# A change to a kernel

A Trainium2 kernel in raw Bass. Each change is traced through the code before it is run; then its result is given, and at the end why.

## The inputs

From the reference program:

~~~python
D_MODEL = 1024
BATCH = 1
SEQ = 1024
DEPTH = 2
N_MIXERS = 2
N_MLA = (DEPTH + 1) // 2
N_LRU = DEPTH // 2
MLA_HEADS = 8
QK_NOPE_DIM = 128
QK_ROPE_DIM = 64
V_HEAD_DIM = 128
Q_LORA_RANK = 384
KV_LORA_RANK = 256
ROPE_THETA = 10000.0
Q_BLOCK = 128
ATTN_SCALE = 1.0 / math.sqrt(QK_NOPE_DIM + QK_ROPE_DIM)
LRU_WIDTH = D_MODEL
LRU_BLOCKS = 8
LRU_BLOCK_SIZE = LRU_WIDTH // LRU_BLOCKS
CONV_WIDTH = 4
LRU_C = 8.0
FFN_HIDDEN = 4 * D_MODEL
NORM_EPS = 1e-6
kernel_name = "hybrid_mla_rglru_sandwich_trunk"
_drawn_inputs = setup_inputs
def setup_inputs(seed: int = 0) -> dict:
    key = jax.random.key(seed)
    ks = jax.random.split(key, 24)
    f32 = jnp.float32
    def nrm(k, shape, fan_in):
        return jax.random.normal(k, shape, f32) * (fan_in ** -0.5)
    def gain(k, shape):
        return 1.0 + 0.05 * jax.random.normal(k, shape, f32)
    x = jax.random.normal(ks[0], (BATCH, SEQ, D_MODEL), f32)
    positions = jnp.broadcast_to(jnp.arange(SEQ, dtype=jnp.int32), (BATCH, SEQ))
    mla_in = Q_LORA_RANK + KV_LORA_RANK + QK_ROPE_DIM
    u = jax.random.uniform(ks[14], (N_LRU, LRU_WIDTH), f32, 0.9, 0.999)
    s0 = u ** (1.0 / LRU_C)
    lam = jnp.log(s0) - jnp.log1p(-s0)
    return {
        "x": x,
        "positions": positions,
        "mix_pre_norm": gain(ks[1], (DEPTH, D_MODEL)),
        "mix_post_norm": gain(ks[2], (DEPTH, D_MODEL)),
        "ffn_pre_norm": gain(ks[3], (DEPTH, D_MODEL)),
        "ffn_post_norm": gain(ks[4], (DEPTH, D_MODEL)),
        "mla_w_in": nrm(ks[5], (N_MLA, D_MODEL, mla_in), D_MODEL),
        "mla_q_norm": gain(ks[6], (N_MLA, Q_LORA_RANK)),
        "mla_kv_norm": gain(ks[7], (N_MLA, KV_LORA_RANK)),
        "mla_w_uq": nrm(ks[8], (N_MLA, Q_LORA_RANK, MLA_HEADS * (QK_NOPE_DIM + QK_ROPE_DIM)), Q_LORA_RANK),
        "mla_w_ukv": nrm(ks[9], (N_MLA, KV_LORA_RANK, MLA_HEADS * (QK_NOPE_DIM + V_HEAD_DIM)), KV_LORA_RANK),
        "mla_w_o": nrm(ks[10], (N_MLA, MLA_HEADS * V_HEAD_DIM, D_MODEL), MLA_HEADS * V_HEAD_DIM),
        "lru_w_in": nrm(ks[11], (N_LRU, D_MODEL, 2 * LRU_WIDTH), D_MODEL),
        "lru_conv_w": nrm(ks[12], (N_LRU, CONV_WIDTH, LRU_WIDTH), CONV_WIDTH),
        "lru_conv_b": 0.01 * jax.random.normal(ks[13], (N_LRU, LRU_WIDTH), f32),
        "lru_w_a": nrm(ks[15], (N_LRU, LRU_BLOCKS, LRU_BLOCK_SIZE, LRU_BLOCK_SIZE), LRU_BLOCK_SIZE),
        "lru_b_a": 0.01 * jax.random.normal(ks[16], (N_LRU, LRU_WIDTH), f32),
        "lru_w_x": nrm(ks[17], (N_LRU, LRU_BLOCKS, LRU_BLOCK_SIZE, LRU_BLOCK_SIZE), LRU_BLOCK_SIZE),
        "lru_b_x": 0.01 * jax.random.normal(ks[18], (N_LRU, LRU_WIDTH), f32),
        "lru_lambda": lam,
        "lru_w_out": nrm(ks[19], (N_LRU, LRU_WIDTH, D_MODEL), LRU_WIDTH),
        "ffn_w_up": nrm(ks[20], (DEPTH, D_MODEL, FFN_HIDDEN), D_MODEL),
        "ffn_w_down": nrm(ks[21], (DEPTH, FFN_HIDDEN, D_MODEL), FFN_HIDDEN),
    }
def setup_inputs(seed=0):
    import zlib
    import numpy as np
    out = dict(_drawn_inputs(seed))
    spreads = {}
    factors = {'lru_conv_b': 4.212, 'lru_b_a': 63.146, 'lru_b_x': 24.706}
    for name, (base, spread) in spreads.items():
        noise = np.random.default_rng([zlib.crc32(name.encode()), seed]).standard_normal(out[name].shape)
        drawn = base * np.exp(spread * noise) if base else spread * noise
        out[name] = __import__('jax').numpy.asarray(drawn.astype(out[name].dtype))
    for name, factor in factors.items():
        out[name] = (out[name] * factor).astype(out[name].dtype)
    return out
~~~

## The kernel

This version passes the check below. Parts that the changes do not touch are left out, as marked.

~~~python
from collections import namedtuple
from contextlib import ExitStack
import numpy as np
import concourse.bass as bass
from concourse import mybir
F32 = mybir.dt.float32
F32R = mybir.dt.float32r
BF16 = mybir.dt.bfloat16
I32 = mybir.dt.int32
ACT = mybir.ActivationFunctionType
ALU = mybir.AluOpType
AX = mybir.AxisListType
P = 128
D = 1024
SEQ = 1024
TB = SEQ // P
KT = D // P
HALF = 512
# ... lines 19 to 22 left out
QK, KK = QRANK // P, KVRANK // P
# ... lines 24 to 31 left out
FFN = 4 * D
FG = 4
MLP_GROUPS = FFN // P // FG
CONV = 4
CH = D // P
# ... lines 37 to 39 left out
KB = 1024
# ... lines 41 to 43 left out
AT_W = AT_RAW + 16 * KB
def inverse_frequencies():
    return (ROPE_THETA ** (-np.arange(0, ROPE, 2) / ROPE)).astype(np.float32)
def trunk(nc, x, positions, inv_freq, gains, qkv_gain, w_in_q, w_in_kv, w_heads, w_rope, w_o,
          w_rec, w_gate, w_ax, lru_vec, w_out, w_up, w_down, out):
    base = (nc.sbuf_base + 31) // 32 * 32
    def at(name, shape, dtype, offset):
        return nc.alloc_sbuf_tensor_at(name, [P, *shape], dtype, offset=base + offset)
    with ExitStack() as ctx:
        def sems(stage, *names):
            return namedtuple(stage, names)(*(ctx.enter_context(nc.semaphore(f"{stage}_{n}")) for n in names))
        xs = [nc.dram_tensor(f"x_after_{n}", (TB, P, D), F32, kind="Internal").ap() for n in range(3)]
        ps = ctx.enter_context(nc.psum_tensor("ps", [P, 8, HALF], F32))
# ... lines 57 to 61 left out
        junk = at("junk", [D], BF16, 2048)
        stat = at("stat", [6, 6, TB], F32, 4096)
# ... lines 64 to 68 left out
        stat1 = at("stat1", [3, 2 * TB], F32, 5856)
        hth = at("hth", [KT, SEQ], F32R, AT_HT)
# ... lines 71 to 77 stand in the diff
        def three_passes(pe, dst, wh, wl, xh, xl, first, last):
            pe.matmul(dst, wh, xh, start=first, stop=False)
            pe.matmul(dst, wh, xl, start=False, stop=False)
            return pe.matmul(dst, wl, xh, start=False, stop=last)
        E = sems("end", "x_in0", "x_in1", "gain_in", "y_ready", "ss_y", "var_y", "rstd_y", "scaled", "x_new", "ss_x", "var_x",
                 "rstd_x", "hn", "turned", "ht_hi", "ht_lo", "x_out0", "x_out1")
        def pre(n, k):
            return TB * n + k
        def post(n, k):
            return TB * (n - 1) + k
        def x_loaded(n, tb):
# ... lines 89 to 120 stand in the diff
                    act.wait_ge(copies, step + 1)
                    act.activation(rows[:, step, :], psf[:, step % 2 * D:step % 2 * D + D], ACT.Copy).then_inc(E.y_ready, 1)
                act.wait_ge(E.y_ready, post(n, step + 1))
                act.wait_ge(E.ss_x, pre(min(n, 3), max(0, step - 1)) if n < 4 else pre(3, TB))
                act.wait_ge(E.ss_y, post(n, step))
                act.activation(junk[:], rows[:, step, :], ACT.Square,
                               accum_out=stat[:, 0, n, step:step + 1]).then_inc(E.ss_y, 1)
            tb = step - 1
            if 0 <= tb < TB and n < 4:
                if n > 0:
                    act.wait_ge(E.x_new, post(n, tb + 1))
                else:
                    act.wait_ge(*x_loaded(n, tb))
# ... lines 134 to 140 stand in the diff
                act.wait_ge(E.turned, pre(n, tb + 1))
                src = psf[:, 2 * D + tb % 2 * D:3 * D + tb % 2 * D].rearrange("p (f t) -> p f t", f=KT)
                act.activation(hth[:, :, tb * P:(tb + 1) * P], src, ACT.Copy).then_inc(E.ht_hi, 1)
        def end_gpsimd(pool, n, step):
            if step < TB and n > 0:
                col = slice(step, step + 1)
                pool.wait_ge(E.ss_y, post(n, step + 1))
                pool.tensor_scalar(stat[:, 1, n, col], stat[:, 0, n, col], 1.0 / D, NORM_EPS, ALU.mult, ALU.add).then_inc(E.var_y, 1)
                pool.wait_ge(E.var_y, post(n, step + 1))
                pool.tensor_tensor(stat[:, 2, n, col], stat[:, 1, n, col], power[:], ALU.pow).then_inc(E.rstd_y, 1)
# ... lines 151 to 157 stand in the diff
                if n < 4:
                    pool.wait_ge(E.ss_x, pre(n, tb + 1))
                    pool.tensor_scalar(stat[:, 4, n, col], stat[:, 3, n, col], 1.0 / D, NORM_EPS, ALU.mult, ALU.add).then_inc(E.var_x, 1)
                    pool.wait_ge(E.var_x, pre(n, tb + 1))
                    pool.tensor_tensor(stat[:, 5, n, col], stat[:, 4, n, col], power[:], ALU.pow).then_inc(E.rstd_x, 1)
        def end_vector(dve, n, step):
            tb = step - 1
            if 0 <= tb < TB and n > 0:
                if tb == 0:
# ... lines 167 to 173 stand in the diff
                    dve.wait_ge(E.gain_in, gains_loaded(n))
                if n == 0:
                    dve.wait_ge(*x_loaded(n, tb))
# ... lines 177 to 184 stand in the diff
                src = psf[:, 2 * D + tb % 2 * D:3 * D + tb % 2 * D].rearrange("p (f t) -> p f t", f=KT)
                dst = slice(tb * P, (tb + 1) * P)
                dve.tensor_tensor(htl[:, :, dst], src, f32(hth[:, :, dst]), ALU.subtract).then_inc(E.ht_lo, 1)
        def end_tensor(pe, n, tb):
            if not 0 <= tb < TB or n == 4:
                return
            pe.wait_ge(E.hn, pre(n, tb + 1))
            if tb >= 2:
                pe.wait_ge(E.ht_lo, pre(n, tb - 1))
            for f in range(KT):
                col = 2 * D + tb % 2 * D + f * P
# ... lines 196 to 202 stand in the diff
        PROJ = {n: sems(f"proj{n}", "raw_in0", "raw_in1", "raw_in2", "raw_in3", "w_hi", "w_lo", "a_hi", "a_lo", "y_done")
                for n in (1, 3)}
        def proj_loads(sp, n, w, chunks):
            q = PROJ[n]
            for k in chunks:
                if k >= 4:
                    sp.wait_ge(q.w_lo, k - 3)
                sp.dma_start(raw[:, k % 4, :], w[k]).then_inc((q.raw_in0, q.raw_in1, q.raw_in2, q.raw_in3)[k % 4], 16)
# ... lines 211 to 227 left out
        def proj_tensor(pe, n):
            q = PROJ[n]
            for step in range(STEPS):
                if step < TB:
# ... lines 232 to 234 left out
                    for k in range(KT):
# ... lines 236 to 239 left out
                        for c in range(D // HALF):
                            dst = ps[:, tb % 2 * 2 + c, :]
                            cut = slice(c * HALF, (c + 1) * HALF)
                            mm = three_passes(pe, dst, hth[:, k, blk], htl[:, k, blk], wo_h[k][:, cut], wo_l[k][:, cut],
# ... lines 244 to 246 left out
        u_h = at("u_h", [FG, SEQ], F32R, AT_W)
        u_l = at("u_l", [FG, SEQ], F32R, AT_W + 16 * KB)
        dn_h = at("dn_h", [FG, D], F32R, AT_W + 32 * KB)
        dn_l = at("dn_l", [FG, D], F32R, AT_W + 48 * KB)
        up_h = [at(f"up_h{s}", [KT, P], F32R, AT_W + (72 - 8 * s) * KB) for s in range(2)]
        up_l = [at(f"up_l{s}", [KT, P], F32R, AT_W + (76 - 8 * s) * KB) for s in range(2)]
        relu = at("relu", [2, HALF], F32, AT_W + 80 * KB)
        squared = at("squared", [2, HALF], F32, AT_W + 84 * KB)
        MLP = {n: sems(f"mlp{n}", "raw_in0", "raw_in1", "raw_in2", "raw_in3", "w_hi", "w_lo", "up_done", "relu", "sq",
# ... lines 256 to 268 stand in the diff
            def load(src, row, slot, split_before):
                sp.wait_ge(q.w_lo, split_before)
                sp.dma_start(raw[:, slot, :], src[layer, row]).then_inc(ins[slot], 16)
            def group(g, last):
                rows_ = [sp.snap(g * FG + i) for i in range(2, FG + 2)] if not isinstance(g, int) else [g * FG + i for i in range(2, FG + 2)]
                load(w_up, rows_[0], 0, 8 * g + 1)
                load(w_down, rows_[0], 1, 8 * g + 2)
                load(w_up, rows_[1], 2, 8 * g + 3)
                load(w_down, rows_[1], 3, 8 * g + 4)
# ... lines 278 to 285 left out
        def mlp_chunk(n, g, kind, i):
            slot = SLOT[kind, i % FG]
            early = (kind, i) in (("down", 0), ("down", 1))
# ... lines 289 to 292 left out
        def mlp_first_up(n, i):
            return i, 16, up_h[i][:].rearrange("p a b -> p (a b)"), up_l[i][:].rearrange("p a b -> p (a b)")
        def split_hi(act, q, chunk):
            slot, arrived, hi, lo = chunk
            act.wait_ge((q.raw_in0, q.raw_in1, q.raw_in2, q.raw_in3)[slot], arrived)
            act.activation(hi, raw[:, slot, 0:hi.shape[1]], ACT.Copy).then_inc(q.w_hi, 1)
        def split_lo(dve, q, chunk, count):
            slot, arrived, hi, lo = chunk
            dve.wait_ge(q.w_hi, count)
# ... lines 302 to 310 stand in the diff
                    act.activation(relu[:, i % 2, :], ps[:, 4 + i % 4, :], ACT.Relu).then_inc(q.relu, 1)
                    act.wait_ge(q.relu, 8 * g + i + 1)
                    act.activation(u_h[:, ft, half * HALF:(half + 1) * HALF], relu[:, i % 2, :], ACT.Square).then_inc(q.u_hi, 1)
# ... lines 314 to 333 stand in the diff
                group(g, False)
                act.wait_ge(q.down_done, 8 * g + 8)
# ... lines 336 to 344 stand in the diff
                    dve.tensor_tensor(u_l[:, ft, cut], squared[:, i % 2, :], f32(u_h[:, ft, cut]), ALU.subtract).then_inc(q.u_lo, 1)
# ... lines 346 to 368 stand in the diff
                for tb in range(TB):
                    add(g, tb, q.y_sum)
            group(MLP_GROUPS - 1, True)
            dve.wait_ge(q.y_sum, 1 + TB * (MLP_GROUPS - 1))
            for step in range(STEPS):
# ... lines 374 to 381 stand in the diff
            pool.memset(rows[:], 0.0).then_inc(q.y_sum, 1)
            def group(g):
                for i in range(2 * FG):
                    pool.wait_ge(q.relu, 8 * g + i + 1)
                    if i >= 2:
                        pool.wait_ge(q.u_lo, 8 * g + i - 1)
                    pool.tensor_tensor(squared[:, i % 2, :], relu[:, i % 2, :], relu[:, i % 2, :], ALU.mult).then_inc(q.sq, 1)
            with pool.Fori(0, MLP_GROUPS - 1) as g:
                group(g)
# ... lines 391 to 399 stand in the diff
                        pe.wait_ge(q.w_lo, 8 * g + (5 if ft == 2 else 7))
                    if i >= 4:
                        pe.wait_ge(q.relu, 8 * g + i - 3)
                    for k in range(KT):
                        mm = three_passes(pe, ps[:, 4 + i % 4, :], up_h[ft % 2][:, k, :], up_l[ft % 2][:, k, :],
                                          hth[:, k, half * HALF:(half + 1) * HALF], htl[:, k, half * HALF:(half + 1) * HALF],
                                          k == 0, k == KT - 1)
                    mm.then_inc(q.up_done, 1)
# ... lines 408 to 431 stand in the diff
                else:
                    pe.wait_ge(E.y_ready, post(n, tb - 1))
            for step in range(STEPS):
                if step < TB:
                    down(MLP_GROUPS - 1, step, last_bank_free)
                if step == 0:
                    pe.wait_ge(q.relu, 8 * MLP_GROUPS)
                end_tensor(pe, n, step - 3)
        wq_h = at("wq_h", [KT, QRANK], F32R, AT_W)
# ... lines 441 to 601 left out
        def mla_in_tensor(pe):
            def turn(i):
# ... lines 604 to 607 left out
                for f in range(tiles):
                    mm = pe.transpose(ps[:, 2 + i % 2, f * P:(f + 1) * P], latent[:, i % 2, f * P:(f + 1) * P], ident[:])
# ... lines 610 to 719 left out
            def project(g, step, j, i):
                n = aux(step, j, i)
                act.wait_ge(B.projected, NPROJ * g + projections(step, j, i))
                act.activation(part_of(step, j, i)[0], aux_src(n), ACT.Copy).then_inc(B.aux_hi, 1)
# ... lines 724 to 768 left out
        def mla_vector(dve):
            def project(g, step, j, i):
                n = aux(step, j, i)
                m = proj_order.index((step, j, i))
                hi, lo = part_of(step, j, i)
                dve.wait_ge(B.aux_hi, len(proj_order) * g + m + 1)
                dve.tensor_tensor(lo, aux_src(n), f32(hi), ALU.subtract).then_inc(B.aux_free, 1)
# ... lines 776 to 786 left out
            with dve.Fori(0, GROUPS) as g:
# ... lines 788 to 818 left out
                for j in range(GH):
                    pending = None
                    for step, i in head_steps(j):
# ... lines 822 to 837 left out
                        elif step == "turn":
# ... lines 839 to 841 left out
                            half, kb, q0 = key_block(i)
# ... lines 843 to 853 left out
        def mla_tensor(pe):
# ... lines 855 to 857 left out
            def project(g, step, j, i):
                n = aux(step, j, i)
                bank_wait(g, n)
                hh, hl = hw_h[j % 2], hw_l[j % 2]
                pe.wait_ge(B.hw_lo, GH * g + j + 1)
                cut = slice(i * HALF, (i + 1) * HALF)
                if step == "q":
                    for k in range(QK):
                        w = slice(k * P, (k + 1) * P)
                        mm = three_passes(pe, aux_src(n), hh[:, w], hl[:, w], cq_h[:, k, cut], cq_l[:, k, cut], k == 0, k == QK - 1)
                elif step == "k":
                    for k in range(KK):
                        w = slice((QK + k) * P, (QK + k + 1) * P)
                        mm = three_passes(pe, aux_src(n), hh[:, w], hl[:, w], ckv_h[:, k, cut], ckv_l[:, k, cut], k == 0, k == KK - 1)
                else:
                    for t in range(4):
                        blk = slice((4 * i + t) * P, (4 * i + t + 1) * P)
                        for k in range(KK):
                            w = slice((QK + KK + k) * P, (QK + KK + k + 1) * P)
                            mm = three_passes(pe, aux_src(n)[:, t * P:(t + 1) * P], ckv_h[:, k, blk], ckv_l[:, k, blk],
                                              hh[:, w], hl[:, w], k == 0, k == KK - 1)
                mm.then_inc(B.projected, 1)
            pe.wait_ge(A.lo, 2 * TB)
            pe.wait_ge(A.k_lo, 2)
            with pe.Fori(0, GROUPS) as g:
                pe.wait_ge(B.rw_lo, g + 1)
                def rope_product(t):
                    bank_wait(g, t)
                    for b in range(2):
                        blk = slice((2 * t + b) * P, (2 * t + b + 1) * P)
                        for k in range(QK):
                            mm = three_passes(pe, aux_src(t)[:, b * 256:(b + 1) * 256], cq_h[:, k, blk], cq_l[:, k, blk],
# ... lines 890 to 892 left out
                for t in range(4):
# ... lines 894 to 896 left out
                    for b in range(2):
# ... lines 898 to 900 left out
                        for h in range(GH):
                            mm = pe.transpose(ps[:, 4 + n % 2, h * P:(h + 1) * P], qsplit[:, b, h].rearrange("p a b -> p (a b)"), ident[:])
# ... lines 903 to 906 left out
                for j in range(GH):
                    qh, ql, kh, kl = qn_h[j % 2], qn_l[j % 2], kn_h[j % 2], kn_l[j % 2]
                    pe.wait_ge(B.aux_free, AUX * g + aux("k", j, 1) + 1)
                    for step, i in head_steps(j):
                        if step in "qkv":
                            project(g, step, j + 1, i)
                        elif step == "scores":
# ... lines 914 to 917 left out
                            for c in range(i // 4 + 1):
# ... lines 919 to 923 left out
                                mm = pe.matmul(dst, qrot[:, j, blk], krot_l[:, keys], start=False, stop=c < i // 4)
                            mm = pe.matmul(ps[:, i % 2 * 2 + c, width - P:width], identr[:], maskr[:], start=False, stop=True)
                            mm.then_inc(B.scores, 1)
                        elif step == "turn":
                            half, kb, q0 = key_block(i)
# ... lines 929 to 931 left out
                            for q in range(q0 // P, 4):
                                mm = pe.transpose(ps[:, 4 + n % 2, q * P:(q + 1) * P], probs[:, q, kb * P:(kb + 1) * P], ident[:])
                            mm.then_inc(B.turned, 1)
                        else:
                            half, kb, q0 = key_block(i)
                            m = 12 * j + i
                            n = aux("out", j, half)
# ... lines 939 to 942 left out
                            mm = three_passes(pe, aux_src(n)[:, q0:HALF], v_h[:, kb, :], v_l[:, kb, :], pt_h[:, m % 2, q0:HALF],
                                              pt_l[:, m % 2, q0:HALF], kb == 0, i in (3, 11))
                            mm.then_inc(B.pv, 1)
# ... lines 946 to 953 stand in the diff
        xc_l = at("xc_l", [SEQ], F32R, AT_W + 14 * KB)
        PAD = CONV - 1
        rec = at("rec", [SEQ + 8], F32, AT_W + 18 * KB)
        o = AT_W + 23 * KB
        xc = at("xc", [SEQ], F32, o)
        gate = at("gate", [SEQ], F32, o + 4 * KB)
# ... lines 960 to 967 left out
        vec = at("vec", [CH, VEC], F32, 6304)
        tilev = at("tilev", [VEC], F32, 6624)
        dtmp = at("dtmp", [5, CH], F32, 6688)
        V_CONV_B, V_B_A, V_B_X, V_LAM, V_DECAY, V_DECAY2 = range(CONV, VEC)
# ... lines 972 to 981 stand in the diff
                sp.wait_ge(L.w_lo, 3 * n + 1)
                sp.dma_start(raw[:, 0, :], w_rec[row]).then_inc(L.raw_in0, 16)
                sp.wait_ge(L.w_lo, 3 * n + 2)
                sp.dma_start(raw[:, 1, :], w_gate[row]).then_inc(L.raw_in1, 16)
                sp.wait_ge(L.w_lo, 3 * n + 3)
                sp.dma_start(raw[:, 2, 0:2 * P], w_ax[row]).then_inc(L.raw_in2, 16)
        LRU_WEIGHTS = {"rec": (0, rec_h, rec_l), "gate": (1, gw_h, gw_l), "ax": (2, ax_h, ax_l)}
        def lru_split_hi(act, n, which):
            slot, hi, lo = LRU_WEIGHTS[which]
            act.wait_ge((L.raw_in0, L.raw_in1, L.raw_in2)[slot], 16 * n + 16)
            act.activation(flat(hi), raw[:, slot, 0:flat(hi).shape[1]], ACT.Copy).then_inc(L.w_hi, 1)
        def lru_split_lo(dve, n, which):
            slot, hi, lo = LRU_WEIGHTS[which]
            dve.wait_ge(L.w_hi, 3 * n + slot + 1)
            dve.tensor_tensor(flat(lo), raw[:, slot, 0:flat(hi).shape[1]], f32(flat(hi)), ALU.subtract).then_inc(L.w_lo, 1)
        BANKS_REC, BANKS_GATE, BANKS_R, BANKS_I = 0, 2, 4, 6
        def pair(b):
            return psf[:, b * HALF:b * HALF + D]
        def tile_vec(k):
            return tilev[:, k:k + 1]
        def lru_scalar(act):
            act.wait_ge(L.vec_in, 16)
# ... lines 1004 to 1010 stand in the diff
                act.activation(rec[:, PAD:PAD + SEQ], pair(BANKS_REC), ACT.Copy).then_inc(L.rec_copied, 1)
                if not last:
                    lru_split_hi(act, n + 1, "rec")
                act.wait_ge(L.conv, CONV * n + CONV)
                act.activation(xc_h[:], xc[:], ACT.Copy).then_inc(L.xc_hi, 1)
                act.wait_ge(L.gate_done, n + 1)
                act.activation(gate[:], pair(BANKS_GATE), ACT.Gelu_apprx_tanh).then_inc(L.gated, 1)
                if not last:
                    lru_split_hi(act, n + 1, "gate")
                act.wait_ge(L.ax_done, n + 1)
                act.activation(rgate[:], pair(BANKS_R), ACT.Sigmoid, bias=tile_vec(V_B_A)).then_inc(L.sigmoid, 1)
                act.activation(igate[:], pair(BANKS_I), ACT.Sigmoid, bias=tile_vec(V_B_X)).then_inc(L.sigmoid, 1)
                act.wait_ge(L.sigmoid, 2 * n + 1)
                act.activation(tanh[:], rgate[:], ACT.Tanh, scale=tile_vec(V_DECAY)).then_inc(L.tanh, 1)
                act.activation(winv[:], rgate[:], ACT.Exp, scale=tile_vec(V_DECAY2)).then_inc(L.estimate, 1)
                act.wait_ge(L.tanh, n + 1)
                act.activation(root[:], tanh[:], ACT.Sqrt, scale=4.0).then_inc(L.root, 1)
                if not last:
                    lru_split_hi(act, n + 1, "ax")
# ... lines 1030 to 1032 left out
        def lru_setup_vector(dve):
# ... lines 1034 to 1046 left out
            for k in range(15, 1, -2):
                after(dve.scalar_tensor_tensor(out=p, in0=p, scalar=1.0 / k, in1=s2, op0=ALU.add, op1=ALU.mult))
            after(dve.scalar_tensor_tensor(out=p, in0=p, scalar=1.0, in1=s, op0=ALU.add, op1=ALU.mult))
            after(dve.tensor_scalar(s, vec[:, :, V_LAM], -1.0, 0.0, ALU.mult, ALU.max))
            after(dve.scalar_tensor_tensor(out=p, in0=p, scalar=2.0, in1=s, op0=ALU.mult, op1=ALU.add))
            after(dve.tensor_scalar(vec[:, :, V_DECAY], p, LRU_C / 2, None, ALU.mult))
            after(dve.tensor_scalar(vec[:, :, V_DECAY2], p, -LRU_C, None, ALU.mult))
# ... lines 1054 to 1060 stand in the diff
                dve.tensor_copy(tilev[:], vec_flat[:, bass.ds(n * VEC, VEC)] if not last else vec_flat[:, n * VEC:(n + 1) * VEC]).then_inc(L.tile_vec, 1)
                dve.wait_ge(L.tile_vec, n + 1)
                dve.wait_ge(L.rec_copied, n + 1)
                dve.tensor_scalar(xc[:], rec[:, PAD:PAD + SEQ], tile_vec(CONV - 1), tile_vec(V_CONV_B), ALU.mult, ALU.add).then_inc(L.conv, 1)
                for k in range(CONV - 1):
                    dve.wait_ge(L.conv, CONV * n + k + 1)
                    dve.scalar_tensor_tensor(out=xc[:], in0=rec[:, k:k + SEQ], scalar=tile_vec(k), in1=xc[:], op0=ALU.mult,
                                             op1=ALU.add).then_inc(L.conv, 1)
# ... lines 1069 to 1099 left out
        def lru_gpsimd(pool):
            pool.wait_ge(MLP[2].down_done, TB * MLP_GROUPS)
            pool.memset(rec[:, 0:PAD], 0.0).then_inc(L.padded, 1)
            def tile(n):
                pool.wait_ge(L.sigmoid, 2 * n + 2)
                pool.tensor_tensor(igate[:], igate[:], xc[:], ALU.mult).then_inc(L.ix, 1)
                pool.wait_ge(L.u, n + 1)
                pool.wait_ge(L.ix, n + 1)
                pool.tensor_tensor(bgate[:], bgate[:], igate[:], ALU.mult).then_inc(L.b, 1)
# ... lines 1109 to 1126 stand in the diff
                    for half in range(2):
# ... lines 1128 to 1136 stand in the diff
        def _(sp):
# ... lines 1138 to 1169 stand in the diff
            end_loads(sp, 4)
            end_sync(sp, 4)
        @block.scalar
        def _(act):
# ... lines 1174 to 1181 left out
            mla_in_scalar(act)
            mla_scalar(act)
# ... lines 1184 to 1202 stand in the diff
        @block.vector
        def _(dve):
# ... lines 1205 to 1209 left out
            mla_in_vector(dve)
            mla_vector(dve)
# ... lines 1212 to 1227 stand in the diff
            pool.memset(mask[:], 0.0).then_inc(C.zeroed, 1)
            pool.memset(power[:], -0.5).then_inc(C.power, 1)
# ... lines 1230 to 1262 left out
def packed(inputs):
# ... lines 1264 to 1275 left out
    ax = np.stack([f("lru_w_a")[0], f("lru_w_x")[0]], axis=2).reshape(CH, P, 2 * P)
    vec = np.concatenate([f("lru_conv_w")[0], f("lru_conv_b"), f("lru_b_a"), f("lru_b_x"), f("lru_lambda")])
    gains = np.stack([f(k)[layer] for layer in range(2)
                      for k in ("mix_pre_norm", "mix_post_norm", "ffn_pre_norm", "ffn_post_norm")])
    up = f("ffn_w_up").reshape(2, KT, P, FFN // P, P).transpose(0, 3, 2, 1, 4).reshape(2, FFN // P, P, KT * P)
# ... lines 1281 to 1309 left out
~~~

## The check

Each version is built for the chip and then run in the instruction-level simulator with its race detector on. The run must end, and the outputs must be finite and agree with the reference within bounds. A version can fail by a data race, a semaphore race, a deadlock, NaN or inf, wrong values, a read of memory that it has not written, or a refusal by the build. The simulator fills memory that was never written with NaN and refuses most reads of bytes that still belong to an earlier tile.

## Change 1, to the kernel above

~~~diff
--- before.py
+++ after.py
@@ -71,7 +71,8 @@
         htl = at("htl", [KT, SEQ], F32R, AT_HT + 32 * KB)
         raw = at("raw", [4, D], F32, AT_RAW)
         rows = at("rows", [TB, D], F32, AT_S)
-        gain = at("gain", [2, D], F32, AT_W + 64 * KB)
+        gain0 = at("gain0", [D], F32, AT_W + 64 * KB)
+        GAIN = 2
         xt = at("xt", [2, D], F32, AT_W + 80 * KB)
         def f32(ap):
             return ap.bitcast(F32)
@@ -89,32 +90,38 @@
             return (E.x_in0, E.x_in1)[tb % 2], 16 * (TB // 2 * n + tb // 2 + 1)
         def x_stored(n, tb):
             return (E.x_out0, E.x_out1)[tb % 2], 16 * (TB // 2 * (n - 1) + tb // 2 + 1)
+        def x_block(n, tb):
+            return rows[:, tb, :] if n == 0 else xt[:, tb % 2, :]
         def gains_loaded(n):
             return 16 * (2 * n + 1 if n < 4 else 2 * n)
         x_src = [x, x, *xs]
         x_dst = [None, *xs, out]
         def end_loads(sp, n):
-            if n > 0:
-                sp.dma_start(gain[:, 0, :], gains[2 * n - 1:2 * n, :].partition_broadcast(P)).then_inc(E.gain_in, 16)
+            if n == 0:
+                sp.dma_start(rows[:, 0, :], x_src[0][0]).then_inc(x_loaded(0, 0)[0], 16)
+                sp.dma_start(gain0[:], gains[0:1, :].partition_broadcast(P)).then_inc(E.gain_in, 16)
+                for tb in range(1, TB):
+                    sp.dma_start(rows[:, tb, :], x_src[0][tb]).then_inc(x_loaded(0, tb)[0], 16)
+                return
+            sp.dma_start(raw[:, GAIN, :], gains[2 * n - 1:2 * n, :].partition_broadcast(P)).then_inc(E.gain_in, 16)
             if n < 4:
-                sp.dma_start(gain[:, 1, :], gains[2 * n:2 * n + 1, :].partition_broadcast(P)).then_inc(E.gain_in, 16)
+                sp.dma_start(raw[:, GAIN + 1, :], gains[2 * n:2 * n + 1, :].partition_broadcast(P)).then_inc(E.gain_in, 16)
             sp.dma_start(xt[:, 0, :], x_src[n][0]).then_inc(E.x_in0, 16)
             sp.dma_start(xt[:, 1, :], x_src[n][1]).then_inc(E.x_in1, 16)
         def end_sync(sp, n):
             for tb in range(TB):
-                x_in, x_out = (E.x_in0, E.x_out0) if tb % 2 == 0 else (E.x_in1, E.x_out1)
-                if n > 0:
-                    sp.wait_ge(E.x_new, post(n, tb + 1))
-                    sp.dma_start(x_dst[n][tb], xt[:, tb % 2, :]).then_inc(x_out, 16)
+                sp.wait_ge(E.x_new, post(n, tb + 1))
+                sp.dma_start(x_dst[n][tb], xt[:, tb % 2, :]).then_inc(x_stored(n, tb)[0], 16)
                 if tb + 2 < TB:
-                    if n > 0:
-                        sp.wait_ge(*x_stored(n, tb))
+                    sp.wait_ge(*x_stored(n, tb))
                     if n < 4:
                         sp.wait_ge(E.hn, pre(n, tb + 1))
-                    sp.dma_start(xt[:, tb % 2, :], x_src[n][tb + 2]).then_inc(x_in, 16)
-            if n > 0:
-                sp.wait_ge(*x_stored(n, TB - 2))
-                sp.wait_ge(*x_stored(n, TB - 1))
+                    sp.dma_start(xt[:, tb % 2, :], x_src[n][tb + 2]).then_inc(x_loaded(n, tb + 2)[0], 16)
+            sp.wait_ge(*x_stored(n, TB - 2))
+            sp.wait_ge(*x_stored(n, TB - 1))
+            if n < 4:
+                sp.wait_ge(E.hn, pre(n, TB))
+        DVE_SUMS = 6
         def end_scalar(act, n, step, copies):
             if step < TB and n > 0:
                 if copies:
@@ -134,7 +141,7 @@
                 act.wait_ge(E.ss_x, pre(n, tb))
                 if n > 0:
                     act.wait_ge(E.ss_y, post(n, min(step + 1, TB)))
-                act.activation(junk[:], xt[:, tb % 2, :], ACT.Square,
+                act.activation(junk[:], x_block(n, tb), ACT.Square,
                                accum_out=stat[:, 3, n, tb:tb + 1]).then_inc(E.ss_x, 1)
             tb = step - 3
             if 0 <= tb < TB and n < 4:
@@ -151,7 +158,7 @@
             tb = step - 1
             if 0 <= tb < TB:
                 col = slice(tb, tb + 1)
-                if n > 0:
+                if 0 < n and tb < DVE_SUMS:
                     pool.wait_ge(*x_loaded(n, tb))
                     pool.wait_ge(E.scaled, post(n, tb + 1))
                     pool.tensor_tensor(xt[:, tb % 2, :], xt[:, tb % 2, :], rows[:, tb, :], ALU.add).then_inc(E.x_new, 1)
@@ -167,7 +174,12 @@
                     dve.wait_ge(E.gain_in, gains_loaded(n))
                 dve.wait_ge(E.rstd_y, post(n, tb + 1))
                 dve.scalar_tensor_tensor(out=rows[:, tb, :], in0=rows[:, tb, :], scalar=stat[:, 2, n, tb:tb + 1],
-                                         in1=gain[:, 0, :], op0=ALU.mult, op1=ALU.mult).then_inc(E.scaled, 1)
+                                         in1=raw[:, GAIN, :], op0=ALU.mult, op1=ALU.mult).then_inc(E.scaled, 1)
+                if tb >= DVE_SUMS:
+                    dve.wait_ge(*x_loaded(n, tb))
+                    dve.wait_ge(E.scaled, post(n, tb + 1))
+                    dve.wait_ge(E.x_new, post(n, tb))
+                    dve.tensor_tensor(xt[:, tb % 2, :], xt[:, tb % 2, :], rows[:, tb, :], ALU.add).then_inc(E.x_new, 1)
             tb = step - 2
             if 0 <= tb < TB and n < 4:
                 if n == 0 and tb == 0:
@@ -177,8 +189,8 @@
                 else:
                     dve.wait_ge(E.x_new, post(n, tb + 1))
                 dve.wait_ge(E.rstd_x, pre(n, tb + 1))
-                dve.scalar_tensor_tensor(out=rows[:, tb, :], in0=xt[:, tb % 2, :], scalar=stat[:, 5, n, tb:tb + 1],
-                                         in1=gain[:, 1, :], op0=ALU.mult, op1=ALU.mult).then_inc(E.hn, 1)
+                dve.scalar_tensor_tensor(out=rows[:, tb, :], in0=x_block(n, tb), scalar=stat[:, 5, n, tb:tb + 1],
+                                         in1=gain0[:] if n == 0 else raw[:, GAIN + 1, :], op0=ALU.mult, op1=ALU.mult).then_inc(E.hn, 1)
             tb = step - 3
             if 0 <= tb < TB and n < 4:
                 dve.wait_ge(E.ht_hi, pre(n, tb + 1))
@@ -196,7 +208,7 @@
                 mm = pe.transpose(psf[:, col:col + P], rows[:, tb, f * P:(f + 1) * P], ident[:])
             mm.then_inc(E.turned, 1)
         STEPS = TB + 3
-        EARLY = 6
+        EARLY = (5, 7)
         aT = at("aT", [KT * SEQ], F32, AT_S)
         wo_h = [at(f"wo_h{k}", [D], F32R, AT_W + 8 * KB * k) for k in range(KT)]
         wo_l = [at(f"wo_l{k}", [D], F32R, AT_W + 8 * KB * k + 4 * KB) for k in range(KT)]
@@ -256,13 +268,16 @@
                        "u_hi", "u_lo", "down_done", "y_sum") for n in (2, 4)}
         SLOT = {("up", 0): 0, ("up", 1): 1, ("down", 0): 2, ("down", 1): 3,
                 ("up", 2): 0, ("down", 2): 1, ("up", 3): 2, ("down", 3): 3}
-        def mlp_loads_first(sp, n, layer):
+        def mlp_loads_first(sp, n, layer, kinds):
             q = MLP[n]
-            sp.dma_start(raw[:, 0, :], w_up[layer, 0]).then_inc(q.raw_in0, 16)
-            sp.dma_start(raw[:, 1, :], w_up[layer, 1]).then_inc(q.raw_in1, 16)
-            sp.dma_start(raw[:, 2, :], w_down[layer, 0]).then_inc(q.raw_in2, 16)
-            sp.dma_start(raw[:, 3, :], w_down[layer, 1]).then_inc(q.raw_in3, 16)
+            if "up" in kinds:
+                sp.dma_start(raw[:, 0, :], w_up[layer, 0]).then_inc(q.raw_in0, 16)
+                sp.dma_start(raw[:, 1, :], w_up[layer, 1]).then_inc(q.raw_in1, 16)
+            if "down" in kinds:
+                sp.dma_start(raw[:, 2, :], w_down[layer, 0]).then_inc(q.raw_in2, 16)
+                sp.dma_start(raw[:, 3, :], w_down[layer, 1]).then_inc(q.raw_in3, 16)
         SPLITS = [("down", 0), ("down", 1), ("up", 2), ("down", 2), ("up", 3), ("down", 3), ("up", 4), ("up", 5)]
+        UP_ORDER = [(0, 0), (1, 0), (0, 1), (1, 1), (2, 0), (2, 1), (3, 0), (3, 1)]
         def mlp_sync(sp, n, layer):
             q = MLP[n]
             ins = (q.raw_in0, q.raw_in1, q.raw_in2, q.raw_in3)
@@ -302,9 +317,9 @@
             dve.tensor_tensor(lo, raw[:, slot, 0:hi.shape[1]], f32(hi), ALU.subtract).then_inc(q.w_lo, 1)
         def mlp_scalar(act, n):
             q = MLP[n]
-            def evacuate(g, ft):
-                for half in range(2):
-                    i = 2 * ft + half
+            def evacuate(g, *numbers):
+                for i in numbers:
+                    ft, half = UP_ORDER[i]
                     act.wait_ge(q.up_done, 8 * g + i + 1)
                     if i >= 2:
                         act.wait_ge(q.sq, 8 * g + i - 1)
@@ -314,20 +329,18 @@
             def group(g, last):
                 split_hi(act, q, mlp_chunk(n, g, *SPLITS[0]))
                 split_hi(act, q, mlp_chunk(n, g, *SPLITS[1]))
-                evacuate(g, 0)
+                evacuate(g, 0, 1, 2)
                 split_hi(act, q, mlp_chunk(n, g, *SPLITS[2]))
                 split_hi(act, q, mlp_chunk(n, g, *SPLITS[3]))
-                evacuate(g, 1)
+                evacuate(g, 3)
                 split_hi(act, q, mlp_chunk(n, g, *SPLITS[4]))
                 split_hi(act, q, mlp_chunk(n, g, *SPLITS[5]))
-                evacuate(g, 2)
+                evacuate(g, 4, 5)
                 if not last:
                     split_hi(act, q, mlp_chunk(n, g, *SPLITS[6]))
-                evacuate(g, 3)
+                evacuate(g, 6, 7)
                 if not last:
                     split_hi(act, q, mlp_chunk(n, g, *SPLITS[7]))
-            act.wait_ge(E.hn, pre(n - 1, TB))
-            split_hi(act, q, mlp_first_up(n, 1))
             act.wait_ge(*x_stored(n - 1, TB - 2))
             act.wait_ge(*x_stored(n - 1, TB - 1))
             with act.Fori(0, MLP_GROUPS - 1) as g:
@@ -336,9 +349,9 @@
             group(MLP_GROUPS - 1, True)
         def mlp_vector(dve, n, early):
             q = MLP[n]
-            def evacuate(g, ft):
-                for half in range(2):
-                    i = 2 * ft + half
+            def evacuate(g, *numbers):
+                for i in numbers:
+                    ft, half = UP_ORDER[i]
                     cut = slice(half * HALF, (half + 1) * HALF)
                     dve.wait_ge(q.sq, 8 * g + i + 1)
                     dve.wait_ge(q.u_hi, 8 * g + i + 1)
@@ -346,23 +359,22 @@
             def group(g, last):
                 split_lo(dve, q, mlp_chunk(n, g, *SPLITS[0]), 8 * g + 3)
                 split_lo(dve, q, mlp_chunk(n, g, *SPLITS[1]), 8 * g + 4)
-                evacuate(g, 0)
+                evacuate(g, 0, 1, 2)
                 split_lo(dve, q, mlp_chunk(n, g, *SPLITS[2]), 8 * g + 5)
                 split_lo(dve, q, mlp_chunk(n, g, *SPLITS[3]), 8 * g + 6)
-                evacuate(g, 1)
+                evacuate(g, 3)
                 split_lo(dve, q, mlp_chunk(n, g, *SPLITS[4]), 8 * g + 7)
                 split_lo(dve, q, mlp_chunk(n, g, *SPLITS[5]), 8 * g + 8)
-                evacuate(g, 2)
+                evacuate(g, 4, 5)
                 if not last:
                     split_lo(dve, q, mlp_chunk(n, g, *SPLITS[6]), 8 * g + 9)
-                evacuate(g, 3)
+                evacuate(g, 6, 7)
                 if not last:
                     split_lo(dve, q, mlp_chunk(n, g, *SPLITS[7]), 8 * g + 10)
             def add(g, tb, signal):
                 dve.wait_ge(q.down_done, 8 * g + tb + 1)
                 ins = dve.tensor_tensor(rows[:, tb, :], psf[:, tb % 2 * D:tb % 2 * D + D], rows[:, tb, :], ALU.add)
                 ins.then_inc(signal, 1)
-            split_lo(dve, q, mlp_first_up(n, 1), 2)
             dve.wait_ge(q.y_sum, 1)
             with dve.Fori(0, MLP_GROUPS - 1) as g:
                 group(g, False)
@@ -374,8 +386,8 @@
                 if step < TB:
                     add(MLP_GROUPS - 1, step, E.y_ready)
                 end_vector(dve, n, step)
-                if step == EARLY:
-                    early()
+                if step in EARLY:
+                    early(EARLY.index(step))
         def mlp_gpsimd(pool, n):
             q = MLP[n]
             pool.wait_ge(E.turned, pre(n - 1, TB))
@@ -391,9 +403,10 @@
             group(MLP_GROUPS - 1)
         def mlp_tensor(pe, n):
             q = MLP[n]
-            def up(g, order):
-                for ft, half in order:
-                    i = 2 * ft + half
+            def up(g):
+                for i, (ft, half) in enumerate(UP_ORDER):
+                    if i in (0, 2):
+                        pe.wait_ge(E.ht_lo, pre(n - 1, TB // 2 * (half + 1)))
                     if ft < 2:
                         pe.wait_ge(q.w_lo, 8 * g + 1 + ft if isinstance(g, int) and g == 0 else 8 * g + ft + 1)
                     else:
@@ -408,24 +421,23 @@
             def down(g, tb, bank_free):
                 blk = slice(tb * P, (tb + 1) * P)
                 if tb == 0:
-                    pe.wait_ge(q.u_lo, 8 * g + 8)
                     pe.wait_ge(q.w_lo, 8 * g + 8)
                 bank_free(tb)
                 for ft in range(FG):
+                    if tb == 0:
+                        pe.wait_ge(q.u_lo, 8 * g + UP_ORDER.index((ft, 1)) + 1)
                     for c in range(D // HALF):
                         cut = slice(c * HALF, (c + 1) * HALF)
                         mm = three_passes(pe, ps[:, tb % 2 * 2 + c, :], u_h[:, ft, blk], u_l[:, ft, blk],
                                           dn_h[:, ft, cut], dn_l[:, ft, cut], ft == 0, ft == FG - 1)
                 mm.then_inc(q.down_done, 1)
-            order = [(ft, half) for ft in range(FG) for half in range(2)]
-            pe.wait_ge(E.ht_lo, pre(n - 1, TB))
             with pe.Fori(0, MLP_GROUPS - 1) as g:
-                up(g, order)
+                up(g)
                 def bank_free(tb):
                     pe.wait_ge(q.y_sum, 8 * g + tb if tb >= 2 else 8 * g + 1)
                 for tb in range(TB):
                     down(g, tb, bank_free)
-            up(MLP_GROUPS - 1, order)
+            up(MLP_GROUPS - 1)
             def last_bank_free(tb):
                 if tb < 2:
                     pe.wait_ge(q.y_sum, 1 + TB * (MLP_GROUPS - 1))
@@ -946,8 +958,8 @@
                 pe.wait_ge(B.aux_free, AUX * g + AUX)
         rec_h = at("rec_h", [KT, P], F32R, AT_W + 72 * KB)
         rec_l = at("rec_l", [KT, P], F32R, AT_W + 76 * KB)
-        gw_h = at("gw_h", [KT, P], F32R, AT_W)
-        gw_l = at("gw_l", [KT, P], F32R, AT_W + 4 * KB)
+        gw_h = at("gw_h", [KT, P], F32R, AT_W + 64 * KB)
+        gw_l = at("gw_l", [KT, P], F32R, AT_W + 68 * KB)
         ax_h = at("ax_h", [2, P], F32R, AT_W + 8 * KB)
         ax_l = at("ax_l", [2, P], F32R, AT_W + 9 * KB)
         xc_h = at("xc_h", [SEQ], F32R, AT_W + 10 * KB)
@@ -972,10 +984,13 @@
         L = sems("lru", "vec_in", "raw_in0", "raw_in1", "raw_in2", "w_hi", "w_lo", "setup", "padded", "tile_vec", "rec_done", "gate_done",
                  "ax_done", "rec_copied", "gated", "conv", "xc_hi", "xc_lo", "sigmoid", "tanh", "estimate", "root", "inv", "decay", "u",
                  "ix", "b", "scan", "out")
-        def lru_loads_first(sp):
-            sp.dma_start(raw[:, 0, :], w_rec[0]).then_inc(L.raw_in0, 16)
-            sp.dma_start(raw[:, 1, :], w_gate[0]).then_inc(L.raw_in1, 16)
-            sp.dma_start(raw[:, 2, 0:2 * P], w_ax[0]).then_inc(L.raw_in2, 16)
+        def lru_loads_first(sp, kinds):
+            if "rec" in kinds:
+                sp.dma_start(raw[:, 0, :], w_rec[0]).then_inc(L.raw_in0, 16)
+            if "gate" in kinds:
+                sp.dma_start(raw[:, 1, :], w_gate[0]).then_inc(L.raw_in1, 16)
+            if "ax" in kinds:
+                sp.dma_start(raw[:, 2, 0:2 * P], w_ax[0]).then_inc(L.raw_in2, 16)
         def lru_sync(sp):
             with sp.Fori(0, CH - 1) as n:
                 row = sp.snap(n + 1)
@@ -1004,7 +1019,6 @@
             act.activation(dtmp[:, 0, :], vec[:, :, V_LAM], ACT.Abs).then_inc(L.setup, 1)
             act.wait_ge(L.setup, 1)
             act.activation(dtmp[:, 1, :], dtmp[:, 0, :], ACT.Exp, scale=-1.0).then_inc(L.setup, 1)
-            lru_split_hi(act, 0, "gate")
             lru_split_hi(act, 0, "ax")
             def tile(n, last):
                 act.wait_ge(L.rec_done, n + 1)
@@ -1054,7 +1068,6 @@
         vec_flat = vec[:].rearrange("p a b -> p (a b)")
         def lru_vector(dve):
             lru_setup_vector(dve)
-            lru_split_lo(dve, 0, "gate")
             lru_split_lo(dve, 0, "ax")
             dve.wait_ge(L.padded, 1)
             def tile(n, last):
@@ -1109,18 +1122,18 @@
             with pool.Fori(0, CH) as n:
                 tile(n)
         def lru_tensor(pe):
-            def project(n, which, banks, done):
+            def project(n, which, halves):
                 slot, wh, wl = LRU_WEIGHTS[which]
+                banks, done = ((BANKS_REC, L.rec_done), (BANKS_GATE, L.gate_done))[slot]
                 pe.wait_ge(L.w_lo, 3 * n + slot + 1)
-                for half in range(2):
+                for half in halves:
                     cut = slice(half * HALF, (half + 1) * HALF)
                     for k in range(KT):
                         mm = three_passes(pe, ps[:, banks + half, :], wh[:, k, :], wl[:, k, :], hth[:, k, cut], htl[:, k, cut],
                                           k == 0, k == KT - 1)
-                mm.then_inc(done, 1)
-            def tile(n):
-                project(n, "rec", BANKS_REC, L.rec_done)
-                project(n, "gate", BANKS_GATE, L.gate_done)
+                if 1 in halves:
+                    mm.then_inc(done, 1)
+            def gates(n):
                 pe.wait_ge(L.w_lo, 3 * n + 3)
                 pe.wait_ge(L.xc_lo, n + 1)
                 for g, banks in ((0, BANKS_R), (1, BANKS_I)):
@@ -1128,9 +1141,17 @@
                         cut = slice(half * HALF, (half + 1) * HALF)
                         mm = three_passes(pe, ps[:, banks + half, :], ax_h[:, g, :], ax_l[:, g, :], xc_h[:, cut], xc_l[:, cut], True, True)
                 mm.then_inc(L.ax_done, 1)
+            pe.wait_ge(E.ht_lo, pre(2, TB // 2))
+            project(0, "rec", (0,))
+            project(0, "gate", (0,))
             pe.wait_ge(E.ht_lo, pre(2, TB))
-            with pe.Fori(0, CH) as n:
-                tile(n)
+            project(0, "rec", (1,))
+            project(0, "gate", (1,))
+            gates(0)
+            with pe.Fori(1, CH) as n:
+                project(n, "rec", (0, 1))
+                project(n, "gate", (0, 1))
+                gates(n)
         C = sems("const", "zeroed", "ident", "mask", "power", "rounded")
         block = ctx.enter_context(nc.Block())
         @block.sync
@@ -1138,32 +1159,34 @@
             end_loads(sp, 0)
             mla_in_small(sp)
             mla_in_loads(sp, range(4))
-            end_sync(sp, 0)
             mla_in_loads(sp, range(4, 6))
             sp.dma_start(vec[:, :, 0:VEC_IN], lru_vec).then_inc(L.vec_in, 16)
             mla_loads(sp)
             sp.wait_ge(B.hw_lo, HEADS)
             sp.wait_ge(B.pv, PVS * GROUPS)
             proj_loads(sp, 1, w_o, range(2))
-            end_loads(sp, 1)
             proj_loads(sp, 1, w_o, range(2, KT))
             sp.wait_ge(PROJ[1].w_lo, KT)
-            mlp_loads_first(sp, 2, 0)
+            end_loads(sp, 1)
+            mlp_loads_first(sp, 2, 0, ("up",))
             end_sync(sp, 1)
+            mlp_loads_first(sp, 2, 0, ("down",))
             mlp_sync(sp, 2, 0)
             sp.wait_ge(MLP[2].w_lo, 8 * MLP_GROUPS)
             sp.wait_ge(MLP[2].u_lo, 8 * MLP_GROUPS)
             end_loads(sp, 2)
-            lru_loads_first(sp)
+            lru_loads_first(sp, ("rec", "gate"))
             end_sync(sp, 2)
+            lru_loads_first(sp, ("ax",))
             lru_sync(sp)
             sp.wait_ge(L.w_lo, 3 * CH)
             proj_loads(sp, 3, w_out, range(4))
-            end_loads(sp, 3)
             proj_loads(sp, 3, w_out, range(4, KT))
             sp.wait_ge(PROJ[3].w_lo, KT)
-            mlp_loads_first(sp, 4, 1)
+            end_loads(sp, 3)
+            mlp_loads_first(sp, 4, 1, ("up",))
             end_sync(sp, 3)
+            mlp_loads_first(sp, 4, 1, ("down",))
             mlp_sync(sp, 4, 1)
             sp.wait_ge(MLP[4].w_lo, 8 * MLP_GROUPS)
             sp.wait_ge(MLP[4].u_lo, 8 * MLP_GROUPS)
@@ -1184,19 +1207,19 @@
             proj_scalar(act, 1, B.pv, PVS * GROUPS, B.aux_free, AUX * GROUPS)
             for step in range(STEPS):
                 end_scalar(act, 1, step, PROJ[1].y_done)
-                if step == EARLY:
-                    split_hi(act, MLP[2], mlp_first_up(2, 0))
+                if step in EARLY:
+                    split_hi(act, MLP[2], mlp_first_up(2, EARLY.index(step)))
             mlp_scalar(act, 2)
             for step in range(STEPS):
                 end_scalar(act, 2, step, None)
-                if step == EARLY:
-                    lru_split_hi(act, 0, "rec")
+                if step in EARLY:
+                    lru_split_hi(act, 0, ("rec", "gate")[EARLY.index(step)])
             lru_scalar(act)
             proj_scalar(act, 3, L.out, CH, L.out, CH)
             for step in range(STEPS):
                 end_scalar(act, 3, step, PROJ[3].y_done)
-                if step == EARLY:
-                    split_hi(act, MLP[4], mlp_first_up(4, 0))
+                if step in EARLY:
+                    split_hi(act, MLP[4], mlp_first_up(4, EARLY.index(step)))
             mlp_scalar(act, 4)
             for step in range(STEPS):
                 end_scalar(act, 4, step, None)
@@ -1212,16 +1235,16 @@
             proj_vector(dve, 1)
             for step in range(STEPS):
                 end_vector(dve, 1, step)
-                if step == EARLY:
-                    split_lo(dve, MLP[2], mlp_first_up(2, 0), 1)
-            mlp_vector(dve, 2, lambda: lru_split_lo(dve, 0, "rec"))
+                if step in EARLY:
+                    split_lo(dve, MLP[2], mlp_first_up(2, EARLY.index(step)), EARLY.index(step) + 1)
+            mlp_vector(dve, 2, lambda i: lru_split_lo(dve, 0, ("rec", "gate")[i]))
             lru_vector(dve)
             proj_vector(dve, 3)
             for step in range(STEPS):
                 end_vector(dve, 3, step)
-                if step == EARLY:
-                    split_lo(dve, MLP[4], mlp_first_up(4, 0), 1)
-            mlp_vector(dve, 4, lambda: None)
+                if step in EARLY:
+                    split_lo(dve, MLP[4], mlp_first_up(4, EARLY.index(step)), EARLY.index(step) + 1)
+            mlp_vector(dve, 4, lambda i: None)
         @block.gpsimd
         def _(pool):
             pool.memset(ident[:], 0.0).then_inc(C.zeroed, 1)
~~~

### Trace

1. The hunks in order.
 - `gain` (8 KB at AT_W+64K) becomes `gain0` (4 KB, same start). Later gains go to `raw` slots 2 and 3.
 - `end_loads` for n=0 loads eight x blocks straight into `rows`, on E.x_in0 and E.x_in1. `end_sync` is now used only for n>0 and gains a last wait on E.hn.
 - `x_block` picks `rows` or `xt` for the Square and for hn.
 - For n>0, blocks 6 and 7 of the residual sum move from pool to dve (`DVE_SUMS = 6`).
 - `EARLY` becomes (5, 7), so two weight splits run inside the end phase.
 - `mlp_loads_first` and `lru_loads_first` are cut by kind.
 - `UP_ORDER` reorders up products and evacuations. PE waits on E.ht_lo by halves and on q.u_lo per ft.
 - `gw_h` and `gw_l` move to AT_W+64K and +68K.
 - `lru_tensor` peels tile 0. The sync, scalar and vector programs are re-sequenced.

2. Gains in `raw`. For n=1, `sp.wait_ge(PROJ[1].w_lo, KT)` precedes `end_loads(sp, 1)`, so the wo splits have read every slot. The first MLP up loads take slots 0 and 1. Down loads into 2 and 3 follow `end_sync`, whose last wait is `E.hn, pre(n, TB)`. The scaling of each block precedes its hn on dve, so both gain rows have been read. For n=2, MLP[2].w_lo reaches 2 + 8(G-1) + 6 = 8G, which frees slots 2 and 3, and the `ax` load into slot 2 comes after `end_sync`. Counts of gain_in: 1 load at n=0, then 2, 2, 2, 1, so the waits are 16, 48, 80, 112 and 128. Each is the total issued by then, so no partial count can meet it.

3. The n=0 loads. The loop issues `sp.dma_start(rows[:, tb, :], x_src[0][tb]).then_inc(x_loaded(0, tb)[0], 16)` for tb=1..7 after tb=0, with no wait between. E.x_in0 therefore receives blocks 0, 2, 4 and 6, all possibly in flight, 16 increments each. E.x_in1 receives 1, 3, 5 and 7. The readers use `act.wait_ge(*x_loaded(n, tb))`: block 0 waits x_in0 >= 16, block 2 >= 32, block 4 >= 48, block 6 >= 64.

4. Can x_in0 >= 16 be reached with block 0 incomplete? The Trainium skill's DMA page says the 16 engines finish independently, each posting its own +1, and that with two DMAs in flight on one semaphore the later one's early completions can fill the earlier one's count. Engine 0 may have posted for blocks 0 and 2 while engine 15 has posted for neither. Being issued on one queue does not order the completions. The old `end_sync(sp, 0)` issued block tb+2 only after `E.hn, pre(n, tb + 1)`, by which time block tb had been consumed, so each threshold had one meaning. For n=0 that wait is gone. Only the last threshold, 64, equals the total. Thresholds 16, 32 and 48 can be met by a mixture, on both semaphores.

5. Does another wait stand in? Act waits only for x_loaded at n=0, since E.x_new is for n>0. Dve waits for x_loaded again and for rstd_x, which derives from act's Square of the same block. None of these waits on DMA completion in another way. The ambiguous wait is not closed, and the Square could also read partly landed rows.

6. Later x loads. For n>0, `end_loads` puts one block on each semaphore. `end_sync` waits x_stored and hn before reusing either, so the alternation holds there.

7. The dve sums. For tb=6, dve waits x_loaded, scaled and `E.x_new, post(n, 6)`. Pool's six increments end exactly there. At tb=7, dve waits for post(n, 7), its own increment. Increments are in a single order.

8. Early up products and PSUM. `up` now starts after `E.ht_lo, pre(n-1, 4)` and writes `ps[:, 4 + i % 4, :]`, bank 4 for i=0 and bank 5 for i=1. Transposes use column 2*D + tb%2*D, so even blocks sit in banks 4 and 5. Block 6 is the last user of those two banks.

9. Has block 6 been read out before i=0 starts? In `end_tensor`, tb=7 waits `E.ht_lo, pre(n, 6)`, which covers blocks 0 to 5. The wait q.w_lo >= 1 is met at step 5, and >= 2 (for i=1) at step 7. Block 6's ht_lo is issued at step 9, after hn of block 7 on dve. PE, released by that hn, transposes block 7 into banks 6 and 7 and may then write bank 4 while act's hth copy or dve's htl subtract of block 6 reads it. The removed `pe.wait_ge(E.ht_lo, pre(n - 1, TB))` used to close this. It is a second, real fault: an unordered write against reads in one bank.

10. The LRU counterpart. Early `project(0, "rec", (0,))` and gate half 0 write banks 0 and 2, not 4 to 7. Their last readers, the `add`s of the last group, precede the hn that PE waited for. Waiting ht_lo pre(2, 4)=20 covers columns 0 to 511. The second halves and `gates` wait for pre(2, 8). L.w_lo order is rec, gate, ax, or 1, 2, 3, which matches the slots. This part is ordered.

11. Moved memory. up_h1/up_l1 (64 to 72 KB) no longer share bytes with a live gain in the n=1 and n=3 phases, so dropping act's E.hn wait is consistent. gw at 64 to 72 KB replaces up_h1/up_l1 after PE has passed the last up products. Some LRU addresses (lines 960 to 967) are left out, so overlap there is undecided.

12. The u_lo waits. For ft=0..3, `UP_ORDER.index((ft, 1)) + 1` is 3, 4, 6, 8, and both halves of each ft lie at or before that index. Ordered.

13. Two faults stand. The n=0 loads give x_in0 and x_in1 thresholds that different DMAs' increments can meet, at the very start of the kernel. The bank 4/5 overlap arrives only at the first MLP. The first is met earlier, so a semaphore race is the forecast. If same-queue DMA increments are taken as ordered, the PSUM race would be reported instead.

Verdict before the run: it fails with a semaphore race (chance of passing: 6 in 100).

### Result

The version failed with a semaphore race.

~~~text
SemaphoreRace: Activation (I-595) waits for semaphore $100 end_x_in0 >= 16, which can be met by SP (I-164) (incremented it to 16) and also by SP (I-171) (incremented it to 64): on hardware the wait may pass after either.
~~~

## Trying a fix

Steps 3 and 4 name it: I-164 and I-171 are SP loads of blocks 0 and 6, raising `end_x_in0` to 16 and 64, and Activation I-595 waits for 16. `end_x_in1` has the same slip. Step 9's bank 4/5 overlap is mended too.

~~~diff
--- before.py
+++ after.py
@@ -102,4 +102,6 @@
                 sp.dma_start(gain0[:], gains[0:1, :].partition_broadcast(P)).then_inc(E.gain_in, 16)
                 for tb in range(1, TB):
+                    if tb >= 2:
+                        sp.wait_ge(*x_loaded(0, tb - 2))
                     sp.dma_start(rows[:, tb, :], x_src[0][tb]).then_inc(x_loaded(0, tb)[0], 16)
                 return
@@ -407,5 +409,5 @@
                 for i, (ft, half) in enumerate(UP_ORDER):
                     if i in (0, 2):
-                        pe.wait_ge(E.ht_lo, pre(n - 1, TB // 2 * (half + 1)))
+                        pe.wait_ge(E.ht_lo, pre(n - 1, TB - 1 + half))
                     if ft < 2:
                         pe.wait_ge(q.w_lo, 8 * g + 1 + ft if isinstance(g, int) and g == 0 else 8 * g + ft + 1)
~~~

Each semaphore now has one x load in flight, so a later increment follows those that a reader counted. SP waits only on its own loads, which cannot deadlock, and no semaphore is added. Product 0 now waits for block 6's subtraction, which itself follows the copy on Activation; product 2 still waits for all eight blocks. The remaining risk is an overlap of `gain0`, the moved `gw` tiles or early loads with left-out lines, which the first fault may have hidden. Chance of passing: 77 in 100.

The patched version passed the check.

The run confirms that the two edits together pass; it was in the simulator, not on a chip. The patch cures the threshold fault: each x load on a semaphore follows the counts before it. It gives up having all eight loads in flight, and SP reaches `mla_in_small(sp)` only after issuing block 7, so after block 5 has landed. No run reported the bank 4/5 race or tested its hunk alone, so that hunk is not proven.

## Why change 1 failed

The rule that decides the case is on the DMA page of the Trainium skill: the engines of one DMA finish independently, so two DMAs in flight on one semaphore can fill each other's count. An increment that a wait did not count is safe if it is ordered after the increments that the wait counted, or after the wait itself. Before the change, `end_sync(sp, 0)` gave that order, by waiting for `E.hn, pre(n, tb + 1)` before it loaded block tb+2. In the patched version SP's wait for block tb-2 gives it.

A chip would be harmed without it: Square, or the `hn` scaling, could read partly landed rows.

The trace in hindsight. The forecast before the run was right, and step 4 decided it.

Step 5 is false at "Act waits only for x_loaded at n=0": `act.wait_ge(E.ss_x, pre(n, tb))` also stands before the Square, though it proves no load. Step 6 is false at "waits x_stored and hn": for n=4, `if n < 4` skips the hn wait.

The second fault of steps 8 and 9, `up` against block 6 in banks 4 and 5, is not in the patched version. Its wait `pre(n - 1, TB - 1 + half)` asks for 7 blocks before i=0 and 8 before i=2. As a separate failure it was not run. Step 11 left one LRU overlap open on unprinted lines; the patched version passed with those addresses unchanged.

To carry over. When a change issues several DMA loads back to back that were once paced by waits, check that each wait asks for the full total then issued on its semaphore; otherwise give each load in flight its own semaphore, or make the issuing engine wait, before it issues the next load on that semaphore, for the earlier load or for every reader of that load to have passed its wait.
